# Start-up of the first token tile: loading, squaring, rstd and normalising the sample rows in column halves

A Trainium2 kernel in raw Bass, reviewed for correctness before it was run.

## The reference

~~~python
import jax, jax.numpy as jnp
from jax import lax
import numpy as np
D_MODEL = 1024
BATCH = 1
SEQ = 512
DEPTH = 2
DEC_BATCH = 8
DEC_SEQ = 16
PAST_LEN = 256
CHUNK = 64
MIX_WIDTH = D_MODEL
RET_WIDTH = MIX_WIDTH // 2
CONV_WIDTH = MIX_WIDTH - RET_WIDTH
N_RET_HEADS = 4
RET_HEAD_DIM = RET_WIDTH // N_RET_HEADS
CONV_K = 3
D_FF = 4 * D_MODEL
ROPE_BASE = 10000.0
RMS_EPS = 1e-6
GN_EPS = 1e-5
IN_COLS = 4 * RET_WIDTH + 3 * CONV_WIDTH
SPLITS = [RET_WIDTH, 2 * RET_WIDTH, 3 * RET_WIDTH, 4 * RET_WIDTH,
          4 * RET_WIDTH + CONV_WIDTH, 4 * RET_WIDTH + 2 * CONV_WIDTH]
kernel_name = "hymba_retention_shortconv_stream_step"
def rms_norm(x, w):
    xf = x.astype(jnp.float32)
    y = xf * lax.rsqrt(jnp.mean(xf * xf, axis=-1, keepdims=True) + RMS_EPS)
    return (y * w.astype(jnp.float32)).astype(x.dtype)
def retention_log_decay():
    return jnp.log(1.0 - jnp.exp2(-5.0 - jnp.arange(N_RET_HEADS, dtype=jnp.float32)))
def rope(x, pos):
    half = RET_HEAD_DIM // 2
    inv = ROPE_BASE ** (-jnp.arange(half, dtype=jnp.float32) / half)
    ang = pos.astype(jnp.float32)[:, None] * inv[None, :]
    cos = jnp.cos(ang)[None, :, None, :]
    sin = jnp.sin(ang)[None, :, None, :]
    x1, x2 = x[..., :half], x[..., half:]
    return jnp.concatenate([x1 * cos - x2 * sin, x1 * sin + x2 * cos], axis=-1)
def retention_chunkwise(q, k, v, r0, chunk):
    b, l, h, d = q.shape
    nc = l // chunk
    def to_chunks(t):
        return t.reshape(b, nc, chunk, h, d).transpose(1, 0, 3, 2, 4)
    lg = retention_log_decay()
    idx = jnp.arange(chunk, dtype=jnp.float32)
    diff = idx[:, None] - idx[None, :]
    causal = diff >= 0
    dmat = jnp.where(causal[None], jnp.exp(jnp.where(causal, diff, 0.0)[None] * lg[:, None, None]), 0.0)
    q_dec = jnp.exp((idx[None, :] + 1.0) * lg[:, None])
    k_dec = jnp.exp((chunk - 1.0 - idx[None, :]) * lg[:, None])
    chunk_dec = jnp.exp(chunk * lg)
    def step(r, qkv):
        qc, kc, vc = qkv
        s = jnp.einsum('bhnd,bhmd->bhnm', qc, kc) * dmat[None]
        o = (jnp.einsum('bhnm,bhmv->bhnv', s, vc)
             + jnp.einsum('bhnd,bhdv->bhnv', qc * q_dec[None, :, :, None], r))
        r = (r * chunk_dec[None, :, None, None]
             + jnp.einsum('bhmd,bhmv->bhdv', kc * k_dec[None, :, :, None], vc))
        return r, o
    r_final, o = lax.scan(step, r0, (to_chunks(q), to_chunks(k), to_chunks(v)))
    o = o.transpose(1, 0, 3, 2, 4).reshape(b, l, h, d)
    return o, r_final
def hybrid_layer(x, pos, r0, conv_buf, chunk, ln1_w, w_in, conv_w, ret_norm_w, w_out,
                 ln2_w, w_up, w_down):
    b, l, _ = x.shape
    n = rms_norm(x, ln1_w)
    proj = n @ w_in
    q, k, v, g, gate_b, gate_c, hc = jnp.split(proj, SPLITS, axis=-1)
    shp = (b, l, N_RET_HEADS, RET_HEAD_DIM)
    qf = rope(q.reshape(shp).astype(jnp.float32), pos)
    kf = rope(k.reshape(shp).astype(jnp.float32), pos) * (RET_HEAD_DIM ** -0.5)
    vf = v.reshape(shp).astype(jnp.float32)
    o, r_new = retention_chunkwise(qf, kf, vf, r0.astype(jnp.float32), chunk)
    mu = jnp.mean(o, axis=-1, keepdims=True)
    oc = o - mu
    o = oc * lax.rsqrt(jnp.mean(oc * oc, axis=-1, keepdims=True) + GN_EPS)
    o = o.reshape(b, l, RET_WIDTH) * ret_norm_w.astype(jnp.float32)
    ret_out = (jax.nn.silu(g.astype(jnp.float32)) * o).astype(x.dtype)
    u = gate_c * hc
    padded = jnp.concatenate([conv_buf.astype(u.dtype), u], axis=1)
    z = padded[:, 0:l] * conv_w[:, 0]
    for j in range(1, CONV_K):
        z = z + padded[:, j:j + l] * conv_w[:, j]
    conv_out = gate_b * z
    new_buf = padded[:, l:]
    x = x + jnp.concatenate([ret_out, conv_out], axis=-1) @ w_out
    h2 = rms_norm(x, ln2_w)
    x = x + jnp.square(jax.nn.relu(h2 @ w_up)) @ w_down
    return x, r_new, new_buf
def setup_inputs(seed: int = 0) -> dict:
    key = jax.random.key(seed)
    ks = jax.random.split(key, 13)
    f32 = jnp.float32
    nrm = jax.random.normal
    return {
        "x_prompt": nrm(ks[0], (BATCH, SEQ, D_MODEL), f32),
        "x_sample": nrm(ks[1], (DEC_BATCH, DEC_SEQ, D_MODEL), f32),
        "state_ret": 0.1 * nrm(ks[2], (DEPTH, DEC_BATCH, N_RET_HEADS, RET_HEAD_DIM, RET_HEAD_DIM), f32),
        "state_conv": nrm(ks[3], (DEPTH, DEC_BATCH, CONV_K - 1, CONV_WIDTH), f32),
        "ln1_w": 1.0 + 0.02 * nrm(ks[4], (DEPTH, D_MODEL), f32),
        "w_in": nrm(ks[5], (DEPTH, D_MODEL, IN_COLS), f32) * D_MODEL ** -0.5,
        "conv_w": nrm(ks[6], (DEPTH, CONV_WIDTH, CONV_K), f32) * CONV_K ** -0.5,
        "ret_norm_w": 1.0 + 0.02 * nrm(ks[7], (DEPTH, RET_WIDTH), f32),
        "w_out": nrm(ks[8], (DEPTH, MIX_WIDTH, D_MODEL), f32) * MIX_WIDTH ** -0.5,
        "ln2_w": 1.0 + 0.02 * nrm(ks[9], (DEPTH, D_MODEL), f32),
        "w_mlp_up": nrm(ks[10], (DEPTH, D_MODEL, D_FF), f32) * D_MODEL ** -0.5,
        "w_mlp_down": nrm(ks[11], (DEPTH, D_FF, D_MODEL), f32) * D_FF ** -0.5,
        "ln_f_w": 1.0 + 0.02 * nrm(ks[12], (D_MODEL,), f32),
    }
def reference(x_prompt, x_sample, state_ret, state_conv, ln1_w, w_in, conv_w, ret_norm_w,
              w_out, ln2_w, w_mlp_up, w_mlp_down, ln_f_w):
    b_p, l_p, _ = x_prompt.shape
    b_s, l_s, _ = x_sample.shape
    pos_p = jnp.arange(l_p)
    pos_s = PAST_LEN + jnp.arange(l_s)
    chunk_p = min(CHUNK, l_p)
    chunk_s = l_s
    xp, xs = x_prompt, x_sample
    ret_p, conv_p, ret_s, conv_s = [], [], [], []
    for i in range(DEPTH):
        r0_p = jnp.zeros((b_p, N_RET_HEADS, RET_HEAD_DIM, RET_HEAD_DIM), jnp.float32)
        buf0_p = jnp.zeros((b_p, CONV_K - 1, CONV_WIDTH), x_prompt.dtype)
        xp, rp, bp = hybrid_layer(xp, pos_p, r0_p, buf0_p, chunk_p, ln1_w[i], w_in[i], conv_w[i],
                                  ret_norm_w[i], w_out[i], ln2_w[i], w_mlp_up[i], w_mlp_down[i])
        xs, rs, bs = hybrid_layer(xs, pos_s, state_ret[i], state_conv[i], chunk_s, ln1_w[i], w_in[i],
                                  conv_w[i], ret_norm_w[i], w_out[i], ln2_w[i], w_mlp_up[i],
                                  w_mlp_down[i])
        ret_p.append(rp)
        conv_p.append(bp)
        ret_s.append(rs)
        conv_s.append(bs)
    y_prompt = rms_norm(xp, ln_f_w)
    y_sample = rms_norm(xs, ln_f_w)
    new_ret_prompt = jnp.stack(ret_p).astype(state_ret.dtype)
    new_conv_prompt = jnp.stack(conv_p).astype(state_conv.dtype)
    new_ret_sample = jnp.stack(ret_s).astype(state_ret.dtype)
    new_conv_sample = jnp.stack(conv_s).astype(state_conv.dtype)
    return (y_prompt, y_sample, new_ret_prompt, new_conv_prompt, new_ret_sample, new_conv_sample)
_drawn_inputs = setup_inputs
def setup_inputs(seed=0):
    import zlib
    import numpy as np
    out = dict(_drawn_inputs(seed))
    spreads = {}
    factors = {'ret_norm_w': 5.777, 'ln_f_w': 8.339, 'ln2_w': 3.457}
    for name, (base, spread) in spreads.items():
        noise = np.random.default_rng([zlib.crc32(name.encode()), seed]).standard_normal(out[name].shape)
        drawn = base * np.exp(spread * noise) if base else spread * noise
        out[name] = __import__('jax').numpy.asarray(drawn.astype(out[name].dtype))
    for name, factor in factors.items():
        out[name] = (out[name] * factor).astype(out[name].dtype)
    return out
~~~

## The kernel before

This version passed the check below.

Parts that the change does not touch are left out, as marked.

~~~python
import numpy as np
import concourse.bass as bass
from concourse import mybir
from contextlib import ExitStack
DEPTH, D, TOK, SEQ, NB, NS = 2, 1024, 640, 512, 8, 16
P = 128
NT = TOK // P
SAMPLE = NT - 1
KT = D // P
H, HD, RW, CW = 4, 128, 512, 512
FT = CW // P
HALF = TOK // 2
NBLK = 4 * D // 1024
HALF_K = KT // 2
UPAD = SEQ + 2 + NB * (NS + 2)
LN_EPS, GN_EPS = 1e-6, 1e-5
ORDER = [SAMPLE, 0, 1, 2, 3]
MLP_PLACE = {0: 0, 1: 1, SAMPLE: 2, 2: 3, 3: 4}
W_IN_ORDER = [1, 2, 0, 3, 5, 6, 4]
GROUPS = ([("K", p) for p in range(NT)] + [("V", p) for p in range(NT)] + [("Q", p) for p in range(NT)]
          + [("G", t) for t in range(NT)]
          + [(s, ft, h) for s in "CHB" for ft in range(FT) for h in range(2)])
GROUP = {g: n for n, g in enumerate(GROUPS)}
MIX = len(GROUPS)
STAGE_START = [GROUP[x] for x in (("K", 0), ("V", 0), ("Q", 0), ("G", 0), ("C", 0, 0), ("H", 0, 0),
                                  ("B", 0, 0))]
MIX_CHUNKS = len(STAGE_START)
PER_LAYER = MIX
CHUNKS = MIX_CHUNKS
WARMING = 7
PIECES = 4
SCALAR_READS = "VC"
MIX_SCALAR = [n for n, g in enumerate(GROUPS) if g[0] in SCALAR_READS]
MIX_VECTOR = [n for n, g in enumerate(GROUPS) if g[0] not in SCALAR_READS]
SCALAR_PER_LAYER = len(MIX_SCALAR)
VECTOR_PER_LAYER = len(MIX_VECTOR)
# ... lines 37 to 40 left out
PARTS = 2 * CHUNKS + 2 * (PIECES - 1)
TURNS = ([("n1", p, c) for p in range(NT) for c in range(2)] + [("k", p) for p in range(NT)]
         + [("q", p) for p in range(NT)] + [("o", t) for t in range(NT)] + [("past",), ("tail",)]
         + [("n2", p, c) for p in range(NT) for c in range(2)])
TURN = {x: n for n, x in enumerate(TURNS)}
SPLIT_TURNS = [n for n, x in enumerate(TURNS) if x[0] == "n1"
# ... lines 47 to 49 left out
GAPS = {("Q", 2): [("S", 0)],
# ... lines 51 to 55 left out
SMALLS = [s for gap in GAPS.values() for s in gap]
SMALL = {s: n for n, s in enumerate(SMALLS)}
TURN_AFTER = {**{("V", p): [("k", p)] for p in range(NT)},
# ... lines 59 to 62 left out
PRODUCTS = 7
B11, B21, SUM_1112, SUM_111222, SUM_1222, B22, SUM_ALL = range(PRODUCTS)
SAMPLE_PARTS = [1, 0, 2]
SAMPLE_PART = {B11: 0, B21: 1, SUM_1222: 0, B22: 2}
QUADS = 2 * NBLK + 1
OUT = -1
ITEMS = QUADS * PRODUCTS
SLOTS = [(0, 1, 3, 2), (3, 1, 2, 0), (2, 1, 0, 3)]
def slot_of(quad, name):
    return SLOTS[quad % 3][("11", "12", "21", "22").index(name)]
RAW_OF = {B11: "11", B21: "21", SUM_1112: "11", SUM_111222: "11", SUM_1222: "12", B22: "22", SUM_ALL: "11"}
SUMS = [(SUM_1112, 0), (SUM_1112, 1), (SUM_111222, 0), (SUM_111222, 1)]
BY_DMA = (1, SUM_1112)
# ... lines 76 to 96 left out
STEPS = mlp_steps()
STEP = {x: n for n, x in enumerate(STEPS)}
# ... lines 99 to 104 left out
X_ADDS = ([(B11, p) for p in range(2)] + [(B21, "sample")]
# ... lines 106 to 113 left out
COPIES = [(i, h) for i in (B11, SUM_1112, SUM_111222) for h in range(2)]
C_SUMS = [(i, h) for i in (B21, SUM_1222, B22) for h in range(2)]
DIFFS = [SUM_1112, SUM_1222, SUM_111222, B22]
def program(nc, x_p, x_s, state_ret, state_conv, norm_rows, ln2_w, w_in, conv_w, ret_w, w_out, w_up, w_down,
            consts, y_p, y_s, new_ret_p, new_conv_p, new_ret_s, new_conv_s):
    f32, f32r = mybir.dt.float32, mybir.dt.float32r
    ALU, ACT = mybir.AluOpType, mybir.ActivationFunctionType
    gamma = [1.0 - 2.0 ** (-5 - h) for h in range(H)]
    ctx = ExitStack()
    with ctx:
        KB = 1024
# ... lines 125 to 139 left out
        UNIT = 8 * KB
# ... lines 141 to 193 left out
        mlp_in = [[place(f"mlp_in{i}_{hl}", [P, 4, HALF], f32r, in_at[i][n]) for n, hl in
                   enumerate(("hi", "lo"))] for i in range(PRODUCTS)]
        t21, s4_raw = [place(f"s_raw{i}", [P, 4, HALF], f32, in_at[i][1]) for i in (SUM_1222, B22)]
        t_diff, s2_raw = [place(f"s_raw{i}", [P, 4, HALF], f32, a_at + offset)
                          for i, offset in ((SUM_1112, 8 * KB), (SUM_111222, 0))]
        mid_at = [vo_at + 5 * KB, spare_at, ret_at]
        sample_mid = [[place(f"sample_mid{i}_{hl}", [P, 4, P], f32r, mid_at[i] + 2 * KB * n) for n, hl in
                       enumerate(("hi", "lo"))] for i in range(3)]
        norm_row = place("norm_row", [P, D], f32)
        NCONST = consts.shape[1]
        const = place("const", [P, NCONST], f32)
        conv_taps = place("conv_taps", [P, FT, 3], f32)
        sums = place("sums", [P, NT], f32)
        var = place("var", [P, NT], f32)
        rstd = place("rstd", [P, NT], f32)
        group_parts = place("group_parts", [P, H, 6], f32)
        group_mv = place("group_mv", [P, H, 2], f32)
        group_var = place("group_var", [P, H], f32)
        group_rstd = place("group_rstd", [P, H], f32)
        minus_half = place("minus_half", [P, H], f32)
        assert at[0] <= nc.sbuf_usable_end, (at[0], nc.sbuf_usable_end)
        c0 = 0
        identity = const[:, 0:P]
        c0 += P
        cos_sin = const[:, c0:c0 + NT * HD].rearrange("p (t c f) -> p t c f", t=NT, c=2)
        c0 += NT * HD
        mask_p = const[:, c0:c0 + RW]
        mask_s = const[:, c0 + RW:c0 + 2 * RW]
        c0 += 2 * RW
        q_decay = const[:, c0:c0 + 2 * H].rearrange("p (c h) -> p c h", c=2)
        k_decay = const[:, c0 + 2 * H:c0 + 4 * H].rearrange("p (c h) -> p c h", c=2)
        stream_of = const[:, c0 + 4 * H:c0 + 4 * H + NB]
        pair = [ctx.enter_context(nc.psum_tensor(f"pair{i}", [P, 2, 512], f32)) for i in range(4)]
# ... lines 227 to 270 left out
        class Signal:
            def __init__(self, name, per_layer, start=0):
                self.sem, self.per_layer, self.start = ctx.enter_context(nc.semaphore(name)), per_layer, start
# ... lines 274 to 276 left out
        identity_in = ctx.enter_context(nc.semaphore("identity_in"))
        consts_in = ctx.enter_context(nc.semaphore("consts_in"))
        x_in = [ctx.enter_context(nc.semaphore(f"x_in{t}")) for t in range(NT)]
        y_out = ctx.enter_context(nc.semaphore("y_out"))
        first_in = [ctx.enter_context(nc.semaphore(f"first_in{k}")) for k in range(PIECES)]
# ... lines 282 to 327 left out
        k_rotated = Signal("k_rotated", NT)
        q_rotated = Signal("q_rotated", NT)
        k_decayed = Signal("k_decayed", NT)
        q_spread_ready = Signal("q_spread_ready", H)
        v_spread_ready = Signal("v_spread_ready", H)
        group_stats = Signal("group_stats", NT)
        group_rstd_ready = Signal("group_rstd_ready", NT)
        o_normed = Signal("o_normed", NT)
        o_scaled = Signal("o_scaled", NT)
        sigmoid_ready = Signal("sigmoid_ready", NT)
        o_gated = Signal("o_gated", NT)
        tail_ready = Signal("tail_ready", 1)
        tap0_ready = Signal("tap0_ready", FT)
        stats_step = Signal("stats_step", NT)
        tap_step = Signal("tap_step", 2 * FT)
        eps_step = Signal("eps_step", 3 * NT, start=2)
        spread_zero = Signal("spread_zero", 1)
        half_ready = ctx.enter_context(nc.semaphore("half_ready"))
        STATS = [1, 2, 3, 0, 4]
        STAT = {p: n for n, p in enumerate(STATS)}
        def sample_cols(t2):
            return t2.rearrange("p (b s) -> p b s", b=NB)
        def u_sample(ft, tap):
            return u[:, ft, SEQ + 2:UPAD].rearrange("p (b s) -> p b s", b=NB)[:, :, tap:tap + NS]
        block = ctx.enter_context(nc.Block())
        def load_x(eng, p):
            t = ORDER[p]
            src = x_s.rearrange("b s d -> (b s) d") if t == SAMPLE else x_p[0, t * P:(t + 1) * P, :]
            eng.dma_start(x[:, t], src).then_inc(x_in[t], 16)
        waits_passed = ctx.enter_context(nc.semaphore("waits_passed"))
        def settle(eng):
            eng.sem_inc(waits_passed, 1)
        @block.sync
        def _(sp):
# ... lines 362 to 365 left out
            def load_unit(layer, chunk, half, src, index):
                if chunk is not None:
                    sp.wait_ge(w_lo_ready.sem, w_lo_ready.at(layer, made(chunk - 1, half)))
                    settle(sp)
                sp.dma_start(w_raw[:, half],
                             src[bass.ds(layer, 1), bass.ds(index, 1), half].rearrange("l s p k c -> (l s p) k c")
                             ).then_inc(raw_in[half].sem, 16)
            def load_norm_row(table, index):
                sp.dma_start(norm_row[:], table[bass.ds(index, 1), :].to_broadcast([P, D])).then_inc(
                    norm_row_in.sem, 16)
            def load_state(layer, h):
                sp.dma_start(past_state[h % 2][:],
                             state_ret[bass.ds(layer, 1), :, h].rearrange("l b d v -> (l d) b v")
                             ).then_inc(state_in[h % 2].sem, 16)
            def store_state(layer, h):
                sp.wait_ge(small_read.sem, small_read.at(layer, SMALL["sb", h] + 1))
                sp.dma_start(new_ret_s[bass.ds(layer, 1), :, h].rearrange("l b d v -> (l d) b v"),
                             past_state[h % 2][:]).then_inc(state_out[h % 2].sem, 16)
            load_x(sp, 0)
            sp.dma_start(norm_row[:], norm_rows[0:1, :].to_broadcast([P, D])).then_inc(norm_row_in.sem, 16)
            for k in range(PIECES):
                sp.dma_start(w_raw[:, 0, k], for_w_in[0, W_IN_ORDER[0], 0, :, k]).then_inc(first_in[k], 16)
            sp.sem_inc(raw_in[0].sem, 16)
            load_x(sp, 1)
            load_unit(0, None, 1, for_w_in, W_IN_ORDER[0])
            load_x(sp, 2)
            sp.dma_start(const[:, P:], consts[:, P:]).then_inc(consts_in, 16)
            load_x(sp, 3)
            load_x(sp, 4)
            with sp.Fori(0, DEPTH) as layer:
                def units(chunk, src, index):
                    for half in range(2):
                        load_unit(layer, chunk, half, src, index)
                sp.wait_ge(step_done.sem, step_done.at(layer, 0))
# ... lines 400 to 408 left out
                units(3, for_w_in, W_IN_ORDER[3])
                sp.wait_ge(xn_ready.sem, xn_ready.at(layer, NT))
                load_norm_row(ln2_w, layer)
                load_unit(layer, 4, 0, for_w_in, W_IN_ORDER[4])
# ... lines 413 to 436 left out
                for quad in range(1, QUADS):
# ... lines 438 to 442 left out
                    if quad == 1:
                        sp.wait_ge(xn_ready.sem, xn_ready.at(layer, 2 * NT))
                        load_norm_row(norm_rows, layer + 1)
                sp.wait_ge(step_done.sem, step_done.at(layer, STEP["up", NBLK - 1, SUM_ALL, 1] + 1))
# ... lines 447 to 458 left out
            for p in range(NT):
                t = ORDER[p]
                sp.wait_ge(xn_ready.sem, xn_ready.at(DEPTH, p + 1))
                dst = y_s.rearrange("b s d -> (b s) d") if t == SAMPLE else y_p[0, t * P:(t + 1) * P, :]
                if p < NT - 1:
                    sp.dma_start(dst, xn[:, p] if p < 2 else x[:, t]).then_inc(y_out, 16)
                else:
                    sp.dma_start(dst[:, 0:D // 2], x[:, t, 0:D // 2]).then_inc(y_out, 16)
                    sp.wait_ge(xn_ready.sem, xn_ready.at(DEPTH, NT + 1))
                    sp.dma_start(dst[:, D // 2:], x[:, t, D // 2:]).then_inc(y_out, 16)
            sp.wait_ge(y_out, 16 * (NT + 1))
        @block.tensor
        def _(pe):
# ... lines 472 to 474 left out
            pe.sem_inc(step_done.sem, 1)
            pe.wait_ge(x_in[SAMPLE], 16)
            for _ in range(WARMING):
                pe.matmul(small_bank[2][:, 0:P], x[:, SAMPLE, 0:P], x[:, SAMPLE, 0:P], start=True, stop=True)
# ... lines 479 to 482 left out
            def tokens_product(out, tile, act, k_of, w_of, before=None):
                ks = k_of
                for n, k in enumerate(ks):
                    if before:
                        before(n)
                    for m, (a, b) in enumerate(three):
                        mm = pe.matmul(out, act[a][:, k, tile * P:(tile + 1) * P], w_of(b, n),
                                       start=(n == 0 and m == 0), stop=(n == len(ks) - 1 and m == 2))
                return mm
            def features_product(out, ft, half, chunk, before=None):
                for k in range(KT):
                    if before:
                        before(k)
                    for m, (a, b) in enumerate(three):
                        mm = pe.matmul(out, w_of(chunk, k // 4, a)[:, k % 4, ft * P:(ft + 1) * P],
                                       norms[b][:, k, half * HALF:(half + 1) * HALF],
                                       start=(k == 0 and m == 0), stop=(k == KT - 1 and m == 2))
                return mm
            def turn(layer, what):
                n = TURN[what]
                kind = what[0]
                last = n - 2 if kind != "n2" else n - 4 if what[1] in (2, 4) else -1
                if last >= 0:
                    pe.wait_ge(turn_read.sem, turn_read.at(layer, last + 1))
                    if last in SPLIT_TURNS:
                        pe.wait_ge(turn_lo.sem, turn_lo.at(layer, split_turns_to(last)))
                out = turned_in(what)
                if kind in ("n1", "n2"):
                    p, c = what[1:]
                    if c == 0:
                        pe.wait_ge(xn_ready.sem, xn_ready.at(layer, NT * (kind == "n2") + p + 1))
                    src = [xn[:, p % 2, (4 * c + i) * P:(4 * c + i + 1) * P] for i in range(4)]
                elif kind == "k":
                    pe.wait_ge(k_rotated.sem, k_rotated.at(layer, what[1] + 1))
                    src = [k_rot[:, ORDER[what[1]], i * P:(i + 1) * P] for i in range(4)]
                elif kind == "q":
                    pe.wait_ge(q_rotated.sem, q_rotated.at(layer, what[1] + 1))
                    src = [q_rot[:, what[1] % 2, i * P:(i + 1) * P] for i in range(4)]
                elif kind == "o":
                    pe.wait_ge(o_gated.sem, o_gated.at(layer, what[1] + 1))
                    src = [o[:, what[1], i * P:(i + 1) * P] for i in range(4)]
                if kind == "past":
                    pe.wait_ge(past_in.sem, past_in.at(layer, 16))
                    settle(pe)
                    for i in range(FT):
                        mm = pe.transpose(out[:, i * 2 * NB:(i + 1) * 2 * NB], conv_rows[0:2 * NB, i * P:(i + 1) * P],
# ... lines 529 to 537 left out
            def small(layer, what):
# ... lines 539 to 565 left out
                elif kind == "so":
                    h = p
                    pe.wait_ge(q_spread_ready.sem, q_spread_ready.at(layer, h + 1))
                    pe.wait_ge(state_in[h % 2].sem, state_in[h % 2].at(layer, 16 * (h // 2 + 1)))
                    pe.matmul(out[:, 0:HD], scores_s[:, h], v[:, SAMPLE, h * HD:(h + 1) * HD], start=True, stop=False)
                    for b in range(NB):
                        mm = pe.matmul(out[:, 0:HD], q_spread[:, b], past_state[h % 2][:, b],
                                       start=False, stop=(b == NB - 1))
                else:
                    h, c = p, int(kind == "sb")
                    pe.wait_ge(v_spread_ready.sem, v_spread_ready.at(layer, h + 1))
                    if (h, c) == (0, 0):
                        pe.wait_ge(k_decayed.sem, k_decayed.at(layer, 1))
                    mm = pe.matmul(out[:], k_rot[:, SAMPLE, h * HD:(h + 1) * HD], v_spread[:, 4 * c:4 * c + 4],
                                   start=True, stop=True)
                mm.then_inc(small_done.sem, 1)
            for c in range(2):
                turn(0, ("n1", 0, c))
            with pe.Fori(0, DEPTH) as layer:
                for n, g in enumerate(GROUPS):
                    stage, chunk = g[0], max(c for c in range(MIX_CHUNKS) if STAGE_START[c] <= n)
                    out = mix_bank[n % 3]
                    if n >= 3:
                        if n - 3 in MIX_SCALAR:
                            pe.wait_ge(scalar_read.sem, scalar_read.at(layer, MIX_SCALAR.index(n - 3) + 1))
                        else:
                            pe.wait_ge(vector_read.sem, vector_read.at(layer, MIX_VECTOR.index(n - 3) + 1))
                    def rows_there(c):
                        last = TURN["n1", g[1], c]
                        pe.wait_ge(turn_read.sem, turn_read.at(layer, last + 1))
                        pe.wait_ge(turn_lo.sem, turn_lo.at(layer, split_turns_to(last)))
                    if stage == "K":
                        rows_there(0)
# ... lines 599 to 745 left out
        def _(act):
# ... lines 747 to 755 left out
            def split_chunk(layer, chunk, groups_before):
                for half in range(2):
                    split_unit(layer, chunk, half, groups_before)
            def square(layer, base, p, tile):
                if p >= 2 and base == 0:
                    act.wait_ge(turned.sem, turned.at(layer, TURN["n1", p - 2, 1] + 1))
                elif p >= 2:
                    act.wait_ge(squares.sem, squares.at(layer, NT + p - 1))
                nc.scalar.activation((squares_2 if base else xn)[:, p % 2], x[:, tile], ACT.Square,
                                     accum_out=sums[:, p:p + 1]).then_inc(squares.sem, 1)
            def read_n2(layer, tile, c, src):
                for half, cols, of in n2_parts(tile):
# ... lines 768 to 800 left out
                    ins.then_inc(turn_read.sem, 1)
                    return
                else:
                    dst, src = conv_rows[0:2 + 2 * NB, :], src[0:2 + 2 * NB, :]
                nc.scalar.activation(dst, src, ACT.Copy).then_inc(turn_read.sem, 1)
            act.dma_start(identity, consts[:, 0:P]).then_inc(identity_in, 16)
            def square1(layer, p):
                act.wait_ge(x_in[ORDER[p]], 16)
                act.wait_ge(x_added.sem, x_added.at(layer, 0))
                square(layer, 0, p, ORDER[p])
            def split_piece(k):
                act.wait_ge(first_in[k], 16)
                nc.scalar.activation(w_of(0, 0, 0)[:, k], w_raw[:, 0, k], ACT.Copy).then_inc(w_hi_ready.sem, 1)
            act.wait_ge(half_ready, 1)
            nc.scalar.activation(group_rstd[:], minus_half[:], ACT.Sigmoid)
            act.wait_ge(x_in[ORDER[0]], 16)
            square(0, 0, 0, ORDER[0])
            for k in range(PIECES - 1):
                split_piece(k)
            read_turn(0, ("n1", 0, 0))
            split_piece(PIECES - 1)
            read_turn(0, ("n1", 0, 1))
            act.wait_ge(x_in[ORDER[1]], 16)
            square(0, 0, 1, ORDER[1])
            split_first(0, 1)
            with act.Fori(0, DEPTH) as layer:
                for c in range(2):
                    read_turn(layer, ("n1", 1, c))
                for p in range(2, NT):
                    square1(layer, p)
                    if p == NT - 1:
                        split_unit(layer, 1, 0, 0)
# ... lines 833 to 933 left out
                def square_hidden(b, hh, of, scale):
                    act.wait_ge(hidden_summed.sem, hidden_summed.at(layer, b * len(C_SUMS) + C_SUMS.index((of, 1)) + 1))
                    nc.scalar.activation(hh, hh, ACT.Relu, scale=scale).then_inc(quarter_relu.sem, 1)
                    act.wait_ge(quarter_relu.sem, quarter_relu.at(layer, 3 * b + {B21: 1, SUM_1222: 2, B22: 3}[of]))
                    nc.scalar.activation(hh, hh, ACT.Square).then_inc(hidden_ready.sem, 1)
                def last_half(b, h):
                    act.wait_ge(step_done.sem, step_done.at(layer, STEP["up", b, SUM_ALL, h] + 1))
                    hh = halves(up21, h)
                    nc.scalar.activation(hh, up_chain[h][:, :, 0:HALF], ACT.Relu).then_inc(last_relu.sem, 1)
                    act.wait_ge(last_relu.sem, last_relu.at(layer, 2 * b + h + 1))
                    nc.scalar.activation(hh, hh, ACT.Square).then_inc(hidden_ready.sem, 1)
                def mid_hi_of(b, n):
                    if n == 2:
# ... lines 947 to 1104 left out
            for p in range(2, NT):
                done = {2: (B22, 1), 3: (SUM_ALL, 0), 4: (SUM_ALL, 1)}[p]
                act.wait_ge(x_added.sem, x_added.at(DEPTH - 1, x_adds_to(NBLK - 1, *done)))
                nc.scalar.activation(squares_out[:, p % 2], x[:, ORDER[p]], ACT.Square,
                                     accum_out=sums[:, p:p + 1]).then_inc(squares.sem, 1)
        @block.gpsimd
        def _(pool):
            nc.gpsimd.memset(minus_half[:], -0.5).then_inc(half_ready, 1)
            pool.wait_ge(half_ready, 1)
            eps_n, turn_of = [0], [0]
            def rstd_of(out, tmp, src, scale, eps, done):
                settle(pool)
                nc.gpsimd.tensor_scalar(tmp, src, scale, eps, ALU.mult, ALU.add).then_inc(eps_step.sem, 1)
                eps_n[0] += 1
                pool.wait_ge(eps_step.sem, eps_step.at(turn_of[0], eps_n[0]))
                nc.gpsimd.tensor_tensor(out, tmp, minus_half[:, 0:tmp.shape[1]], ALU.pow).then_inc(done.sem, 1)
            def row_rstd(layer, base, p):
                pool.wait_ge(squares.sem, squares.at(layer, base + p + 1))
                rstd_of(rstd[:, p:p + 1], var[:, p:p + 1], sums[:, p:p + 1], 1.0 / D, LN_EPS, rstd_ready)
            def rotate(layer, stage, p, dst, done):
                pool.wait_ge(vector_read.sem, vector_read.at(layer, MIX_VECTOR.index(GROUP[stage, p]) + 1))
                a = dst.rearrange("p (h c f) -> p h c f", h=H, c=2)
                b = rope_tmp[:].rearrange("p (h c f) -> p h c f", h=H, c=2)
                nc.gpsimd.tensor_tensor(a[:, :, 0], a[:, :, 0], b[:, :, 1], ALU.subtract)
                nc.gpsimd.tensor_tensor(a[:, :, 1], a[:, :, 1], b[:, :, 0], ALU.add).then_inc(done.sem, 1)
            def decay_k(layer, p):
                if p == 0:
                    pool.wait_ge(consts_in, 16)
                pool.wait_ge(turned.sem, turned.at(layer, TURN["k", p] + 1))
                kk = k_rot[:, ORDER[p]].rearrange("p (h f) -> p h f", h=H)
                nc.gpsimd.tensor_tensor(kk, kk, k_decay[:, int(p == 0)].unsqueeze(2).to_broadcast([P, H, HD]),
                                        ALU.mult).then_inc(k_decayed.sem, 1)
            def spread_q(layer, h):
                pool.wait_ge(turn_read.sem, turn_read.at(layer, TURN["q", 0] + 1))
                if h == 0:
                    pool.wait_ge(spread_zero.sem, spread_zero.at(layer, 1))
                else:
                    pool.wait_ge(small_done.sem, small_done.at(layer, SMALL["so", h - 1] + 1))
                settle(pool)
                ins = nc.gpsimd.tensor_copy(diagonal_blocks(q_spread), sample_cols(qT_s[:, h]))
                ins.then_inc(q_spread_ready.sem, 1)
            def spread_v(layer, h):
                if h >= 1:
                    pool.wait_ge(small_done.sem, small_done.at(layer, SMALL["sb", h - 1] + 1))
                vv = v[:, SAMPLE, h * HD:(h + 1) * HD]
                nc.gpsimd.tensor_tensor(v_spread[:], vv.unsqueeze(1).to_broadcast([P, NB, HD]),
# ... lines 1151 to 1153 left out
                a = t[:].rearrange("p b t -> p (b t)")
                a = a[:, 0:NB * (P + NS)] if NB * (P + NS) <= NB * P else a
                return bass.AP(tensor=a.tensor, offset=a.offset, ap=[list(a.ap[0]), [P + NS, NB], [1, NS]])
            def finish_o(layer, p):
                pool.wait_ge(o_normed.sem, o_normed.at(layer, STAT[p] + 1))
                if STAT[p] == 0:
                    pool.wait_ge(layer_rows_in.sem, layer_rows_in.at(layer, 32))
                oo = o[:, ORDER[p]]
                nc.gpsimd.tensor_tensor(oo, oo, ret_row[:], ALU.mult).then_inc(o_scaled.sem, 1)
            def group_norm(layer, p):
                pool.wait_ge(group_stats.sem, group_stats.at(layer, STAT[p] + 1))
                rstd_of(group_rstd[:], group_var[:], group_mv[:, :, 1], 1.0, GN_EPS, group_rstd_ready)
            def serve_streams(layer, h):
                spread_q(layer, h)
                spread_v(layer, h)
            eps_n[0] = -2
            row_rstd(0, 0, 0)
            row_rstd(0, 0, 1)
            with pool.Fori(0, DEPTH) as layer:
                eps_n[0], turn_of[0] = 0, layer
                pool.wait_ge(step_done.sem, step_done.at(layer, 0))
                settle(pool)
                nc.gpsimd.memset(q_spread[:], 0.0).then_inc(spread_zero.sem, 1)
                for p in range(NT):
                    if p + 2 < NT:
                        row_rstd(layer, 0, p + 2)
                    rotate(layer, "K", p, k_rot[:, ORDER[p]], k_rotated)
                for p in range(NT):
                    decay_k(layer, p)
                pool.wait_ge(scalar_read.sem, scalar_read.at(layer, 1))
                spread_v(layer, 0)
                for p in range(NT):
# ... lines 1186 to 1197 left out
                def add_onto(quad, onto, name, done):
                    settle(pool)
                    pool.dma_start(raws[:, slot_of(quad, onto)], quad_weights(layer, quad, name),
                                   accum_op=ALU.add).then_inc(done.sem, 16)
                def add_half(h):
                    quad, i = BY_DMA
                    pool.wait_ge(half_lo.sem, half_lo.at(layer, 2 * (quad * PRODUCTS + B11) + h + 1))
                    settle(pool)
                    pool.dma_start(raw_half(quad, "11", h), quad_weights(layer, quad, "12")[:, :, h * 256:(h + 1) * 256],
                                   accum_op=ALU.add).then_inc(first_summed[h].sem, 16)
                for quad in range(QUADS):
                    if quad == BY_DMA[0]:
                        slot = slot_of(quad, "12")
                        pool.wait_ge(slot_in[slot].sem, slot_in[slot].at(layer, 16 * (quad + 1)))
                    else:
                        pool.wait_ge(weights_summed.sem, weights_summed.at(layer, sums_to(quad, SUM_1112, 1)))
                    add_onto(quad, "12", "22", onto_12)
                    pool.wait_ge(half_lo.sem, half_lo.at(layer, 2 * (quad * PRODUCTS + SUM_111222) + 2))
                    add_onto(quad, "11", "21", onto_11)
                    if quad == 0:
# ... lines 1218 to 1230 left out
        def _(dve):
# ... lines 1232 to 1247 left out
            def split_chunk(layer, chunk):
                for half in range(2):
                    split_unit(layer, chunk, half)
            def normalise(layer, base, p, tile, row_count):
                dve.wait_ge(rstd_ready.sem, rstd_ready.at(layer, base + p + 1))
                dve.wait_ge(norm_row_in.sem, norm_row_in.at(layer, row_count))
                nc.vector.scalar_tensor_tensor(out=xn[:, p % 2], in0=x[:, tile], scalar=rstd[:, p:p + 1],
                                               in1=norm_row[:], op0=ALU.mult, op1=ALU.mult).then_inc(xn_ready.sem, 1)
            def normalise_last(p, pieces=1):
                dve.wait_ge(rstd_ready.sem, rstd_ready.at(DEPTH, p + 1))
                dve.wait_ge(norm_row_in.sem, norm_row_in.at(DEPTH, 16))
                for i in range(pieces):
                    cols = slice(i * D // pieces, (i + 1) * D // pieces)
                    xx = x[:, ORDER[p], cols]
                    nc.vector.scalar_tensor_tensor(out=xx, in0=xx, scalar=rstd[:, p:p + 1], in1=norm_row[:, cols],
                                                   op0=ALU.mult, op1=ALU.mult).then_inc(xn_ready.sem, 1)
            def read_n2_lo(tile, c, src):
                for half, cols, of in n2_parts(tile):
# ... lines 1266 to 1358 left out
            def gate_o(layer, t):
                n = GROUP["G", t]
                dve.wait_ge(sigmoid_ready.sem, sigmoid_ready.at(layer, t + 1))
                gg = gate[:, (t + 1) % 2]
                nc.vector.tensor_tensor(gg, gg, mix_bank[n % 3][:], ALU.mult).then_inc(vector_read.sem, 1)
            def finish_gate(layer, t):
                dve.wait_ge(vector_read.sem, vector_read.at(layer, MIX_VECTOR.index(GROUP["G", t]) + 1))
                dve.wait_ge(o_scaled.sem, o_scaled.at(layer, STAT[ORDER.index(t)] + 1))
                nc.vector.tensor_tensor(o[:, t], o[:, t], gate[:, (t + 1) % 2], ALU.mult).then_inc(o_gated.sem, 1)
            def add_to_x(layer, b, i, which):
                if which == "sample":
                    dve.wait_ge(step_done.sem, step_done.at(layer, STEP["down sample", b, i] + 1))
                    t, dh, src, op = SAMPLE, int(i == B22), sample_bank, ALU.add
                else:
                    dve.wait_ge(step_done.sem, step_done.at(layer, STEP["down", b, i, 1, which] + 1))
                    t, dh, op = {B11: (0, 0, ALU.add), B21: (0, 0, ALU.add), SUM_1112: (2, 1, ALU.subtract),
                                 SUM_111222: (0, 1, ALU.subtract), SUM_1222: (2, 1, ALU.subtract),
                                 B22: (0, 1, ALU.subtract), SUM_ALL: (2, 0, ALU.add)}[i]
                    t += which
                    src = {B21: bank_b, SUM_1112: bank_c, B22: bank_c}.get(i, bank_a)[which]
                xx = x[:, t, dh * 512:(dh + 1) * 512]
                nc.vector.tensor_tensor(xx, xx, src[:], op).then_inc(x_added.sem, 1)
            normalise(0, 0, 0, ORDER[0], 16)
            split_first(0, 0, range(2))
            read_turn_lo(0, ("n1", 0, 0))
            split_first(0, 0, range(2, PIECES))
            read_turn_lo(0, ("n1", 0, 1))
            normalise(0, 0, 1, ORDER[1], 16)
            split_first(0, 1)
            for c in range(2):
                read_turn_lo(0, ("n1", 1, c))
            with dve.Fori(0, DEPTH) as layer:
                for p in range(NT):
                    if 1 < p + 1 < NT:
                        for c in range(2):
                            read_turn_lo(layer, ("n1", p + 1, c))
                    if p + 2 < NT:
                        normalise(layer, 0, p + 2, ORDER[p + 2], 16)
# ... lines 1397 to 1464 left out
                def weight_sum(quad, i, h):
# ... lines 1466 to 1469 left out
                    out = raw_half(quad, "11", h)
                    nc.vector.tensor_tensor(out, out, raw_half(quad, name, h), ALU.add).then_inc(weights_summed.sem, 1)
                def halves(t, h):
                    return t[:, 2 * h:2 * h + 2]
                def hidden_sum(b, i, h):
# ... lines 1475 to 1481 left out
                    src = (up_chain if i == SUM_1222 else up_other)[h][:, :, 0:HALF]
                    nc.vector.tensor_tensor(hh, hh, src, ALU.add).then_inc(hidden_summed.sem, 1)
                def hidden_mix(b, h):
                    dve.wait_ge(product_copied.sem, product_copied.at(
                        layer, b * len(COPIES) + COPIES.index((SUM_111222, h)) + 1))
                    hh = halves(up12, h)
                    nc.vector.tensor_tensor(hh, hh, halves(up22, h), ALU.add).then_inc(hidden_mixed.sem, 1)
                def sample_lo(b, n):
                    dve.wait_ge(mid_hi.sem, mid_hi.at(layer, mid_to(b, n)))
# ... lines 1491 to 1526 left out
                def last_difference():
                    dve.wait_ge(s3_ready.sem, s3_ready.at(layer, 1))
                    nc.vector.scalar_tensor_tensor(out=s4_raw[:], in0=t12[:], scalar=-1.0, in1=s2_raw[:],
                                                   op0=ALU.mult, op1=ALU.subtract).then_inc(s4_ready.sem, 1)
                def in_diff_lo_of(n):
                    dve.wait_ge(in_diff_hi.sem, in_diff_hi.at(layer, n + 1))
# ... lines 1533 to 1665 left out
                for ft in range(FT):
                    dve.wait_ge(tap0_ready.sem, tap0_ready.at(layer, ft + 1))
                    zp, zs = z[:, ft % 2, 0:SEQ], sample_cols(z[:, ft % 2, SEQ:TOK])
                    for tap in (1, 2):
# ... lines 1670 to 1672 left out
                        nc.vector.scalar_tensor_tensor(out=zs, in0=u_sample(ft, tap), scalar=w, in1=zs,
                                                       op0=ALU.mult, op1=ALU.add).then_inc(tap_step.sem, 1)
                        dve.wait_ge(tap_step.sem, tap_step.at(layer, 2 * ft + tap))
                    for half in range(2):
# ... lines 1677 to 1679 left out
                        nc.vector.tensor_tensor(hidden[:, 1, ft, cols], z[:, ft % 2, cols], mix_bank[n % 3][:, 0:HALF],
                                                ALU.mult).then_inc(vector_read.sem, 1)
                        if (ft, half) == (FT - 1, 0):
                            a_item_lo(OUT, B21)
# ... lines 1684 to 1714 left out
def shape_constants():
    pos = np.concatenate([np.arange(SEQ), np.tile(256 + np.arange(NS), NB)]).astype(np.float32)
# ... lines 1717 to 1733 left out
def kernel(**inputs):
# ... lines 1735 to 1742 left out
    args = [nc.dram_tensor("in_" + n, a[n].shape, mybir.dt.float32, kind="ExternalInput").ap() for n in names]
    outs = [("y_p", (1, SEQ, D)), ("y_s", (NB, NS, D)), ("ret_p", (DEPTH, 1, H, HD, HD)), ("conv_p", (DEPTH, 1, 2, CW)),
            ("ret_s", (DEPTH, NB, H, HD, HD)), ("conv_s", (DEPTH, NB, 2, CW))]
    args += [nc.dram_tensor("out_" + n, s, mybir.dt.float32, kind="ExternalOutput").ap() for n, s in outs]
# ... lines 1747 to 1750 left out
~~~

## The change

The first tile to be normalised is the sample tile, and its normalising and the transposes and products that follow cannot start until its row statistics are known. The change loads it as two DMAs of 512 columns each. ScalarE can then square the left half while the right half is still arriving, and GpSimd combines the two partial sums into one rstd. VectorE normalises the tile in two halves as well, so TensorE can transpose the left four blocks while the right half is being scaled. Later tiles and both layers' loop bodies keep their old path, and the `eps_step` offset drops by one because only one `row_rstd` now runs before the loop.

~~~diff
--- before.py
+++ after.py
@@ -205,8 +205,10 @@
         conv_taps = place("conv_taps", [P, FT, 3], f32)
         sums = place("sums", [P, NT], f32)
         var = place("var", [P, NT], f32)
         rstd = place("rstd", [P, NT], f32)
+        left_sum = place("left_sum", [P, 1], f32)
+        left_var = place("left_var", [P, 1], f32)
         group_parts = place("group_parts", [P, H, 6], f32)
         group_mv = place("group_mv", [P, H, 2], f32)
         group_var = place("group_var", [P, H], f32)
         group_rstd = place("group_rstd", [P, H], f32)
@@ -339,11 +341,14 @@
         tail_ready = Signal("tail_ready", 1)
         tap0_ready = Signal("tap0_ready", FT)
         stats_step = Signal("stats_step", NT)
         tap_step = Signal("tap_step", 2 * FT)
-        eps_step = Signal("eps_step", 3 * NT, start=2)
+        eps_step = Signal("eps_step", 3 * NT, start=1)
         spread_zero = Signal("spread_zero", 1)
         half_ready = ctx.enter_context(nc.semaphore("half_ready"))
+        left_squares = ctx.enter_context(nc.semaphore("left_squares"))
+        left_ready = ctx.enter_context(nc.semaphore("left_ready"))
+        left_xn = ctx.enter_context(nc.semaphore("left_xn"))
         STATS = [1, 2, 3, 0, 4]
         STAT = {p: n for n, p in enumerate(STATS)}
         def sample_cols(t2):
             return t2.rearrange("p (b s) -> p b s", b=NB)
@@ -380,9 +385,11 @@
             def store_state(layer, h):
                 sp.wait_ge(small_read.sem, small_read.at(layer, SMALL["sb", h] + 1))
                 sp.dma_start(new_ret_s[bass.ds(layer, 1), :, h].rearrange("l b d v -> (l d) b v"),
                              past_state[h % 2][:]).then_inc(state_out[h % 2].sem, 16)
-            load_x(sp, 0)
+            for half in range(2):
+                sp.dma_start(x[:, SAMPLE, half * 512:(half + 1) * 512],
+                             x_s.rearrange("b s d -> (b s) d")[:, half * 512:(half + 1) * 512]).then_inc(x_in[SAMPLE], 16)
             sp.dma_start(norm_row[:], norm_rows[0:1, :].to_broadcast([P, D])).then_inc(norm_row_in.sem, 16)
             for k in range(PIECES):
                 sp.dma_start(w_raw[:, 0, k], for_w_in[0, W_IN_ORDER[0], 0, :, k]).then_inc(first_in[k], 16)
             sp.sem_inc(raw_in[0].sem, 16)
@@ -497,9 +504,9 @@
                         mm = pe.matmul(out, w_of(chunk, k // 4, a)[:, k % 4, ft * P:(ft + 1) * P],
                                        norms[b][:, k, half * HALF:(half + 1) * HALF],
                                        start=(k == 0 and m == 0), stop=(k == KT - 1 and m == 2))
                 return mm
-            def turn(layer, what):
+            def turn(layer, what, by_halves=False):
                 n = TURN[what]
                 kind = what[0]
                 last = n - 2 if kind != "n2" else n - 4 if what[1] in (2, 4) else -1
                 if last >= 0:
@@ -508,9 +515,11 @@
                         pe.wait_ge(turn_lo.sem, turn_lo.at(layer, split_turns_to(last)))
                 out = turned_in(what)
                 if kind in ("n1", "n2"):
                     p, c = what[1:]
-                    if c == 0:
+                    if by_halves and c == 0:
+                        pe.wait_ge(left_xn, 1)
+                    elif by_halves or c == 0:
                         pe.wait_ge(xn_ready.sem, xn_ready.at(layer, NT * (kind == "n2") + p + 1))
                     src = [xn[:, p % 2, (4 * c + i) * P:(4 * c + i + 1) * P] for i in range(4)]
                 elif kind == "k":
                     pe.wait_ge(k_rotated.sem, k_rotated.at(layer, what[1] + 1))
@@ -579,9 +588,9 @@
                     mm = pe.matmul(out[:], k_rot[:, SAMPLE, h * HD:(h + 1) * HD], v_spread[:, 4 * c:4 * c + 4],
                                    start=True, stop=True)
                 mm.then_inc(small_done.sem, 1)
             for c in range(2):
-                turn(0, ("n1", 0, c))
+                turn(0, ("n1", 0, c), by_halves=True)
             with pe.Fori(0, DEPTH) as layer:
                 for n, g in enumerate(GROUPS):
                     stage, chunk = g[0], max(c for c in range(MIX_CHUNKS) if STAGE_START[c] <= n)
                     out = mix_bank[n % 3]
@@ -812,10 +821,14 @@
                 act.wait_ge(first_in[k], 16)
                 nc.scalar.activation(w_of(0, 0, 0)[:, k], w_raw[:, 0, k], ACT.Copy).then_inc(w_hi_ready.sem, 1)
             act.wait_ge(half_ready, 1)
             nc.scalar.activation(group_rstd[:], minus_half[:], ACT.Sigmoid)
-            act.wait_ge(x_in[ORDER[0]], 16)
-            square(0, 0, 0, ORDER[0])
+            act.wait_ge(x_in[SAMPLE], 16)
+            nc.scalar.activation(xn[:, 0, 0:512], x[:, SAMPLE, 0:512], ACT.Square, accum_out=left_sum[:]
+                                 ).then_inc(left_squares, 1)
+            act.wait_ge(x_in[SAMPLE], 32)
+            nc.scalar.activation(xn[:, 0, 512:], x[:, SAMPLE, 512:], ACT.Square, accum_out=sums[:, 0:1]
+                                 ).then_inc(squares.sem, 1)
             for k in range(PIECES - 1):
                 split_piece(k)
             read_turn(0, ("n1", 0, 0))
             split_piece(PIECES - 1)
@@ -1165,10 +1178,18 @@
                 rstd_of(group_rstd[:], group_var[:], group_mv[:, :, 1], 1.0, GN_EPS, group_rstd_ready)
             def serve_streams(layer, h):
                 spread_q(layer, h)
                 spread_v(layer, h)
-            eps_n[0] = -2
-            row_rstd(0, 0, 0)
+            pool.wait_ge(left_squares, 1)
+            settle(pool)
+            nc.gpsimd.tensor_scalar(left_var[:], left_sum[:], 1.0 / D, LN_EPS, ALU.mult, ALU.add).then_inc(left_ready, 1)
+            pool.wait_ge(squares.sem, 1)
+            pool.wait_ge(left_ready, 1)
+            nc.gpsimd.tensor_scalar(var[:, 0:1], sums[:, 0:1], 1.0 / D, left_var[:], ALU.mult, ALU.add
+                                    ).then_inc(left_ready, 1)
+            pool.wait_ge(left_ready, 2)
+            nc.gpsimd.tensor_tensor(rstd[:, 0:1], var[:, 0:1], minus_half[:, 0:1], ALU.pow).then_inc(rstd_ready.sem, 1)
+            eps_n[0] = -1
             row_rstd(0, 0, 1)
             with pool.Fori(0, DEPTH) as layer:
                 eps_n[0], turn_of[0] = 0, layer
                 pool.wait_ge(step_done.sem, step_done.at(layer, 0))
@@ -1377,9 +1398,15 @@
                     t += which
                     src = {B21: bank_b, SUM_1112: bank_c, B22: bank_c}.get(i, bank_a)[which]
                 xx = x[:, t, dh * 512:(dh + 1) * 512]
                 nc.vector.tensor_tensor(xx, xx, src[:], op).then_inc(x_added.sem, 1)
-            normalise(0, 0, 0, ORDER[0], 16)
+            dve.wait_ge(rstd_ready.sem, 1)
+            dve.wait_ge(norm_row_in.sem, 16)
+            for half in range(2):
+                cols = slice(half * 512, (half + 1) * 512)
+                nc.vector.scalar_tensor_tensor(out=xn[:, 0, cols], in0=x[:, SAMPLE, cols], scalar=rstd[:, 0:1],
+                                               in1=norm_row[:, cols], op0=ALU.mult, op1=ALU.mult
+                                               ).then_inc((left_xn, xn_ready.sem)[half], 1)
             split_first(0, 0, range(2))
             read_turn_lo(0, ("n1", 0, 0))
             split_first(0, 0, range(2, PIECES))
             read_turn_lo(0, ("n1", 0, 1))
~~~

## The check

The check is the build for the chip, then a run in the instruction-level simulator with its race detector on. The run must end, and the outputs must be finite and agree with the reference within bounds. The ways it can end:

A. it passes
B. a data race: two accesses to the same memory (SBUF, PSUM or DRAM) that nothing orders, a PSUM bank conflict among them
C. a semaphore race: a wait that different increments can meet, or an increment or clear that is not ordered with a wait and can change what the wait sees
D. deadlock or hang: instructions wait on each other for ever, whether the build finds the cycle, the simulator stops, or the run times out
E. NaN or inf turns up in an output or on the way
F. wrong values: finite, but they differ from the reference by more than the check allows
G. a read of memory that was never written or still holds another tile's data, or an access out of bounds
H. the build refuses the kernel: no space, an operand or instruction that the hardware rules do not allow, or a check of the builder such as low-precision accumulation
I. the chip stops the program with an error

## The review, before the run

**Least trusted: `x_in[SAMPLE]`.**
- Before, one DMA added 16 to this semaphore. Now SP issues two back to back, each ending `.then_inc(x_in[SAMPLE], 16)`, with no wait between them. Both are in flight at once, and the total is 32.
- Two engines wait for the middle value. ScalarE runs `act.wait_ge(x_in[SAMPLE], 16)` and then squares `x[:, SAMPLE, 0:512]`. TensorE has the unchanged `pe.wait_ge(x_in[SAMPLE], 16)` before the warming matmuls on `x[:, SAMPLE, 0:P]`.
- A value of 16 should mean that the left half has landed, but it can be reached in several ways: 16 from the left DMA, 16 from the right one, or for example 9 + 7.
- The Trainium skill's page "DMA: Bandwidth & Descriptors" says that completion is not FIFO per issuing engine. It also says that two in-flight DMAs sharing a semaphore can fill each other's count, and asks for one semaphore per in-flight slot. Being issued on the same SP queue therefore does not help.
- Only `act.wait_ge(x_in[SAMPLE], 32)` is unambiguous, because it needs every increment.
- The visible code elsewhere avoids this pattern. `first_in[k]` has a semaphore per piece, `x_in[t]` one per tile, `raw_in[half]` one per half. `y_out` and `layer_rows_in` (`at(layer, 32)`) are shared but waited on only at a total.
- In simulated time the left half probably lands first, so the values would be right. A detector that checks which increments can meet a wait should still object.

**GpSimd chain: safe.**
- `left_squares` ≥ 1 precedes the read of `left_sum`. `squares.sem` ≥ 1 and `left_ready` ≥ 1 precede the read of `sums[:, 0:1]` and `left_var`. `left_ready` ≥ 2 precedes the `pow`.
- All `left_ready` increments come from one engine, and each is waited for before the next instruction.
- The second `tensor_scalar` mixes an immediate with a `[P, 1]` fp32 operand, an ordinary scalar form. It has no `settle`, but `decay_k` and `finish_o` also go without one after waits.

**Counts: safe.**
- `eps_step`: one `row_rstd` remains before the loop. `eps_n` goes from -1 to 0 and the wait is `at(0, 0)` = 1, met by its own increment. The loop then starts from 1, so `start=1` fits, and the 15 per layer are unchanged.
- `squares`, `rstd_ready` and `xn_ready` still get exactly one increment for tile 0. `left_squares` and `left_xn` take the extra ones. The literal waits of 1 match `at(0, 1)`, assuming these signals start at zero, as their earlier uses indicate.
- `norm_row_in` ≥ 16 is the old wait.

**`xn[:, 0]`: safe.**
- ScalarE uses both halves as scratch for its squares.
- VectorE overwrites them only after `rstd_ready` ≥ 1, which follows both squares through GpSimd.
- TensorE reads columns 0:512 after `left_xn` ≥ 1 and the rest after `xn_ready` = 1. `by_halves` selects these in the right order. Inside the loop the flag is False, so the old waits remain.

**`x[:, SAMPLE]` on VectorE: safe** once the ScalarE wait for 32 holds. Its rstd depends on the right-half square, which follows that wait.

**Numerics: safe.** `right/D + (left/D + eps)` is the same variance with another summation order. Eps is added once.

**Space and shapes.** There are two new `[P, 1]` fp32 tiles and three semaphores. The SBUF assert could refuse them only if the layout were nearly full. The half slices match on both sides of each DMA.

**Deadlock.** No new wait depends on a later instruction of its own engine. SP issues both halves without waiting.

Chances: A 17%, B 6%, C 70%, D 1%, E 0.5%, F 1%, G 1%, H 3%, I 0.5%.

Forecast: C.

## The result

The version failed with a semaphore race.

~~~text
SemaphoreRace: Activation (I-6010) waits for semaphore $106 x_in4 >= 16, which can be met by SP (I-126) (incremented it to 16) and also by SP (I-127) (incremented it to 32): on hardware the wait may pass after either.
~~~

## The repair

A later version passed the same check. Against the failing version:

~~~diff
--- before.py
+++ after.py
@@ -339,18 +339,19 @@
         sigmoid_ready = Signal("sigmoid_ready", NT)
         o_gated = Signal("o_gated", NT)
         tail_ready = Signal("tail_ready", 1)
         tap0_ready = Signal("tap0_ready", FT)
         stats_step = Signal("stats_step", NT)
         tap_step = Signal("tap_step", 2 * FT)
         eps_step = Signal("eps_step", 3 * NT, start=1)
         spread_zero = Signal("spread_zero", 1)
         half_ready = ctx.enter_context(nc.semaphore("half_ready"))
+        left_in = ctx.enter_context(nc.semaphore("left_in"))
         left_squares = ctx.enter_context(nc.semaphore("left_squares"))
         left_ready = ctx.enter_context(nc.semaphore("left_ready"))
         left_xn = ctx.enter_context(nc.semaphore("left_xn"))
         STATS = [1, 2, 3, 0, 4]
         STAT = {p: n for n, p in enumerate(STATS)}
         def sample_cols(t2):
             return t2.rearrange("p (b s) -> p b s", b=NB)
         def u_sample(ft, tap):
             return u[:, ft, SEQ + 2:UPAD].rearrange("p (b s) -> p b s", b=NB)[:, :, tap:tap + NS]
@@ -382,19 +383,19 @@
                 sp.dma_start(past_state[h % 2][:],
                              state_ret[bass.ds(layer, 1), :, h].rearrange("l b d v -> (l d) b v")
                              ).then_inc(state_in[h % 2].sem, 16)
             def store_state(layer, h):
                 sp.wait_ge(small_read.sem, small_read.at(layer, SMALL["sb", h] + 1))
                 sp.dma_start(new_ret_s[bass.ds(layer, 1), :, h].rearrange("l b d v -> (l d) b v"),
                              past_state[h % 2][:]).then_inc(state_out[h % 2].sem, 16)
             for half in range(2):
                 sp.dma_start(x[:, SAMPLE, half * 512:(half + 1) * 512],
-                             x_s.rearrange("b s d -> (b s) d")[:, half * 512:(half + 1) * 512]).then_inc(x_in[SAMPLE], 16)
+                             x_s.rearrange("b s d -> (b s) d")[:, half * 512:(half + 1) * 512]).then_inc((left_in, x_in[SAMPLE])[half], 16)
             sp.dma_start(norm_row[:], norm_rows[0:1, :].to_broadcast([P, D])).then_inc(norm_row_in.sem, 16)
             for k in range(PIECES):
                 sp.dma_start(w_raw[:, 0, k], for_w_in[0, W_IN_ORDER[0], 0, :, k]).then_inc(first_in[k], 16)
             sp.sem_inc(raw_in[0].sem, 16)
             load_x(sp, 1)
             load_unit(0, None, 1, for_w_in, W_IN_ORDER[0])
             load_x(sp, 2)
             sp.dma_start(const[:, P:], consts[:, P:]).then_inc(consts_in, 16)
             load_x(sp, 3)
@@ -474,19 +475,19 @@
                     sp.wait_ge(xn_ready.sem, xn_ready.at(DEPTH, NT + 1))
                     sp.dma_start(dst[:, D // 2:], x[:, t, D // 2:]).then_inc(y_out, 16)
             sp.wait_ge(y_out, 16 * (NT + 1))
         @block.tensor
         def _(pe):
             three = ((0, 0), (0, 1), (1, 0))
             norms = (norm_hi, norm_lo)
             pe.sem_inc(group_done.sem, 1)
             pe.sem_inc(step_done.sem, 1)
-            pe.wait_ge(x_in[SAMPLE], 16)
+            pe.wait_ge(left_in, 16)
             for _ in range(WARMING):
                 pe.matmul(small_bank[2][:, 0:P], x[:, SAMPLE, 0:P], x[:, SAMPLE, 0:P], start=True, stop=True)
             pe.wait_ge(identity_in, 16)
             def wait_unit(layer, chunk, half, piece=PIECES - 1):
                 pe.wait_ge(w_hi_ready.sem, w_hi_ready.at(layer, made(chunk, half, piece)))
                 pe.wait_ge(w_lo_ready.sem, w_lo_ready.at(layer, made(chunk, half, piece)))
             def tokens_product(out, tile, act, k_of, w_of, before=None):
                 ks = k_of
                 for n, k in enumerate(ks):
@@ -816,22 +817,22 @@
             def square1(layer, p):
                 act.wait_ge(x_in[ORDER[p]], 16)
                 act.wait_ge(x_added.sem, x_added.at(layer, 0))
                 square(layer, 0, p, ORDER[p])
             def split_piece(k):
                 act.wait_ge(first_in[k], 16)
                 nc.scalar.activation(w_of(0, 0, 0)[:, k], w_raw[:, 0, k], ACT.Copy).then_inc(w_hi_ready.sem, 1)
             act.wait_ge(half_ready, 1)
             nc.scalar.activation(group_rstd[:], minus_half[:], ACT.Sigmoid)
-            act.wait_ge(x_in[SAMPLE], 16)
+            act.wait_ge(left_in, 16)
             nc.scalar.activation(xn[:, 0, 0:512], x[:, SAMPLE, 0:512], ACT.Square, accum_out=left_sum[:]
                                  ).then_inc(left_squares, 1)
-            act.wait_ge(x_in[SAMPLE], 32)
+            act.wait_ge(x_in[SAMPLE], 16)
             nc.scalar.activation(xn[:, 0, 512:], x[:, SAMPLE, 512:], ACT.Square, accum_out=sums[:, 0:1]
                                  ).then_inc(squares.sem, 1)
             for k in range(PIECES - 1):
                 split_piece(k)
             read_turn(0, ("n1", 0, 0))
             split_piece(PIECES - 1)
             read_turn(0, ("n1", 0, 1))
             act.wait_ge(x_in[ORDER[1]], 16)
             square(0, 0, 1, ORDER[1])
~~~

## Which parts matter

Each of these was run through the same check:

- only the part of the repair at lines 348 to 348 (from `left_squares = ctx.enter_context(nc.semaphore("left_squares"))`) of the failing version: failed with a semaphore race, as before
- the repair without its part at lines 391 to 391 (from `x_s.rearrange("b s d -> (b s) d")[:, half * 512:(half + 1) * 512]).the`) of the failing version: deadlocked ("DeadlockException: Deadlock detected! / simulate(): machine quiescent with 45 timeline(s) still parked — deadlock: /   core 0 I-176: parked on SemWait { wait: SyncWait { sync_type: semaphore, id: 156, ant_name: Some("w_lo_ready"), wait_mode: sem_ge_reg, wait_value: None, wait_reg: Some("SP_tmp_173") }, receive_overhead_ns: 0 }")
- the repair without its part at lines 483 to 483 (from `pe.wait_ge(x_in[SAMPLE], 16)`) of the failing version: passed the check
- the repair without its part at lines 825 to 828 (from `act.wait_ge(x_in[SAMPLE], 16)`) of the failing version: deadlocked ("DeadlockException: Deadlock detected! / simulate(): machine quiescent with 33 timeline(s) still parked — deadlock: /   core 0 I-176: parked on SemWait { wait: SyncWait { sync_type: semaphore, id: 156, ant_name: Some("w_lo_ready"), wait_mode: sem_ge_reg, wait_value: None, wait_reg: Some("SP_tmp_173") }, receive_overhead_ns: 0 }")

## Why

**The fault.** `SAMPLE = NT - 1` is 4, so the tool's `x_in4` is `x_in[SAMPLE]`. The old `load_x(sp, 0)` raised it once, by 16. The new loop issues two DMAs in a row from SP, one per half of 512 columns, and both end in `.then_inc(x_in[SAMPLE], 16)`. Nothing on SP waits between them.

In the simulated order the first increment takes the semaphore to 16 and the second to 32. These are the two SP instructions in the message, I-126 and I-127. ScalarE then executes `act.wait_ge(x_in[SAMPLE], 16)` and squares `x[:, SAMPLE, 0:512]` into `left_sum`. It needs "the left half has landed", but the value 16 does not say which DMA supplied it. The tool states this: the wait "can be met by" either one, and "on hardware the wait may pass after either".

The second ScalarE wait, for 32, is sound, since both DMAs must finish to reach it. TensorE's unchanged `pe.wait_ge(x_in[SAMPLE], 16)` has the same ambiguity as the first ScalarE wait. The one message shown names only Activation, so whether TensorE's wait would be reported on its own is not run.

**What removes it.** The repair adds `left_in` and sends the left DMA there through `(left_in, x_in[SAMPLE])[half]`. Each semaphore now gets 16 in total from one DMA. ScalarE waits for `left_in` ≥ 16 before the left square and for `x_in[SAMPLE]` ≥ 16 before the right one. Each wait then has one DMA that can meet it, and that DMA writes the columns read next. This cures the fault; it does not just silence the check.

**What the runs of parts decide.**
- The declaration alone: the same semaphore race.
- Without the changed DMA line, `left_in` is never raised. ScalarE stops at its first wait and TensorE at its own, so the run deadlocks.
- Without the changed ScalarE waits, `x_in[SAMPLE]` reaches only 16. ScalarE stops at `act.wait_ge(x_in[SAMPLE], 32)`, so the run deadlocks.
- Without the changed TensorE wait: the check passes.

The declaration, the DMA line and the ScalarE waits therefore belong together, and the TensorE line is not needed to pass.

**The two deadlocks.** The chain can be followed in code order.
1. ScalarE's waits stand in its start-up, before its `Fori`.
2. GpSimd's start-up waits for `left_squares` and `squares.sem`, which ScalarE raises after its first and its second of those waits.
3. VectorE's start-up waits for `rstd_ready`, which GpSimd raises, and calls `split_first` only after that.
4. SP waits for `w_lo_ready` in `load_unit` once a chunk number is given.

SP's parked wait fits the end of this chain. The lines that raise `w_lo_ready` are left out above, so that last link is an inference.

**Not settled.** Without its TensorE line, the repair has TensorE wait for the right half's DMA and then read left columns in the warming matmuls. That version passed, and the text does not show why its checker accepts this. The repaired TensorE wait is the one that matches the columns read.

## On a chip

Yes, it could do harm. The Trainium skill's page "DMA: Bandwidth & Descriptors" says that a DMA's engines finish independently and that two in-flight DMAs sharing a semaphore can let a wait pass early, with stale partitions seen on trn2. By the code, ScalarE could then square left columns that had not landed, giving a wrong `left_sum`, a wrong rstd and wrong normalised sample rows with no error; no chip run of this kernel is shown.

## The review in hindsight

The review was right, and the deciding step was to compare the new total on `x_in[SAMPLE]` with the values waited for: "the total is 32" and "Two engines wait for the middle value." It separated the ambiguous wait for 16 from the sound wait for 32. It contrasted this with `first_in[k]`, which has one semaphore per piece, and the repair takes that form.

It expected the simulated values to come out right and the detector to object all the same. The detector did object: the message lists the increments as to 16, then to 32, and the report is about which of them could meet the wait. No output values of the failing version are shown.

The parts it called safe are unchanged in the repaired version, which passed. Among them are the GpSimd chain, `start=1` on `eps_step`, the `by_halves` waits and the reuse of `xn[:, 0]`. It also named TensorE's wait as equally ambiguous; the tool reported only ScalarE's, so that point is reasoning that no run of the shared semaphore isolates.

## What to carry to other kernels

When one DMA is split into pieces so that a consumer can start early, give each piece its own semaphore; a wait for a partial total does not say which piece landed, even when one engine issues the pieces in order. Where DMAs in flight together share a semaphore, check that every wait on it asks for the total of them all. After such a split, list every engine's waits on the old semaphore, and change increments and waits together: here, changing the DMA line or ScalarE's waits without the other deadlocked.
